# A change to a kernel

A Trainium2 kernel in raw Bass. Each change is traced through the code before it is run; then its result is given, and at the end why.

## The inputs

From the reference program:

~~~python
D_MODEL = 1024
BATCH = 1
SEQ = 1024
DEPTH = 1
DEC_BATCH = 8
DEC_SEQ = 1
PAST_LEN = 4096
PAGE_SIZE = 128
R_HEADS = 8
R_HEAD = 64
D_R = R_HEADS * R_HEAD
W_LORA = 64
A_LORA = 64
D_SHIFT = 3 * D_R + W_LORA + A_LORA
RWKV_SPLITS = (D_R, 2 * D_R, 3 * D_R, 3 * D_R + W_LORA)
RWKV_GN_EPS = 64e-5
N_HEADS = 8
N_KV = 2
HEAD_DIM = 64
D_N = N_HEADS * HEAD_DIM
D_KV = N_KV * HEAD_DIM
CMP_LEN = 32
CMP_STRIDE = 16
CMP_RATIO = CMP_LEN // CMP_STRIDE
SEL_BLOCK = 64
SEL_RATIO = SEL_BLOCK // CMP_STRIDE
N_SELECT = 16
WINDOW = 512
Q_BLOCK = 128
N_BRANCH = 3
P_DIM = 256
NORM_EPS = 1e-6
IN_SIZES = (D_SHIFT, D_R, D_N, D_KV, D_KV, D_KV, D_KV, D_KV, D_KV, N_BRANCH * N_HEADS, D_N, 2 * D_MODEL)
IN_SPLITS = tuple(int(c) for c in np.cumsum(IN_SIZES)[:-1])
D_IN = sum(IN_SIZES)
kernel_name = 'hybrid_rwkv7_nsa_decode_step'
~~~

The reference program's inputs, by name, type and shape:

~~~text
x_prompt: float32 [1, 1024, 1024]
x_sample: float32 [8, 1, 1024]
cache_k_cmp: float32 [1, 320, 128, 2, 64]
cache_v_cmp: float32 [1, 320, 128, 2, 64]
cache_k_sel: float32 [1, 320, 128, 2, 64]
cache_v_sel: float32 [1, 320, 128, 2, 64]
cache_k_win: float32 [1, 8, 512, 2, 64]
cache_v_win: float32 [1, 8, 512, 2, 64]
state_wkv: float32 [1, 8, 8, 64, 64]
state_shift: float32 [1, 8, 1664]
page_table: int32 [8, 32]
p_prompt: float32 [1, 1, 1024, 256]
p_sample: float32 [1, 8, 1, 256]
norm_g: float32 [1, 1024]
w_in: float32 [1, 1024, 6040]
rwkv_mu: float32 [1, 1664]
rwkv_w0: float32 [1, 512]
rwkv_wB: float32 [1, 64, 512]
rwkv_a0: float32 [1, 512]
rwkv_aB: float32 [1, 64, 512]
rwkv_k_k: float32 [1, 512]
rwkv_k_a: float32 [1, 512]
rwkv_r_k: float32 [1, 8, 64]
rwkv_ln_w: float32 [1, 512]
rwkv_ln_b: float32 [1, 512]
cmp_w1: float32 [1, 2, 2, 16, 64, 64]
cmp_b1: float32 [1, 2, 64]
cmp_w2: float32 [1, 2, 64, 64]
proj_r: float32 [1, 512, 1024]
proj_n: float32 [1, 512, 1024]
w_out: float32 [1, 1024, 1024]
w_pe: float32 [1, 256, 1024]
pe_norm_g: float32 [1, 1024]
w_pg: float32 [1, 1024, 1024]
final_norm_g: float32 [1024]
~~~

## The kernel

This version passes the check below. Parts that the changes do not touch are left out, as marked.

~~~python
from contextlib import ExitStack
import concourse.bass as bass
from concourse import mybir
F32 = mybir.dt.float32
I32 = mybir.dt.int32
ALU = mybir.AluOpType
ACT = mybir.ActivationFunctionType
AX = mybir.AxisListType
P = 128
D = 1024
KC = D // P
NP = 1024
NB = 8
NT = NP // P
TT = NP + NB
CG = TT // 3
HD = 64
DR = 512
NPAIR = DR // P
ZT = (3 * DR + 128) // P
# ... lines 21 to 25 left out
OFF_MGR = OFF_ZGN + DR
# ... lines 27 to 29 left out
NORM_EPS = 1e-6
GN_EPS = 64e-5
KAPPA = 0.6065306597126334
V_NG, V_MU, V_W0, V_A0, V_KK, V_KA, V_RK, V_LW, V_LB, V_B1 = 0, 8, 21, 25, 29, 33, 37, 41, 45, 49
NV = 51
# ... lines 35 to 38 left out
        self.eng, self.sem, self.n = eng, sem, 0
# ... lines 40 to 44 left out
class Stage(ExitStack):
# ... lines 46 to 48 left out
    def sem(self, name):
        self.sems.append(self.nc.alloc_semaphore(name))
        return self.sems[-1]
# ... lines 52 to 57 left out
class Stores:
    def __init__(self, sem):
        self.sem, self.n = sem, 0
    def __call__(self, dma):
        self.n += 1
        dma.then_inc(self.sem, 16)
    def wait(self, eng):
        eng.wait_ge(self.sem, 16 * self.n)
def bc(ap, axis, n):
    a = ap.unsqueeze(axis)
# ... lines 68 to 208 stand in the diff
        return ctx.enter_context(nc.sbuf_tensor(name, shape, F32))
    S, T = sb("s_state", [NR, HD, HD]), sb("s_term", [NR, HD, HD])
    vt = sb("s_vec_t", [4 * NB, 6, P])
    v = sb("s_vec", [NR, 6, HD])
    lw, lb = sb("s_lw", [NR, HD]), sb("s_lb", [NR, HD])
    sa, out, dup = sb("s_sa", [NR, HD]), sb("s_out", [NR, HD]), sb("s_dup", [NR, 2, HD])
    mean, var, sq = sb("s_mean", [NR, 1]), sb("s_var", [NR, 1]), sb("s_sq", [NR, HD])
    in_s, vt_ps, vt_o, v_out, v_in, od, sqd, root, dps, dupd, dvd = (ctx.sem(n) for n in (
        "in_state", "sv_turned", "sv_copied", "sv_stored", "sv_loaded", "rs_order", "rs_sq", "rs_root", "rs_turned",
        "rs_dup", "rs_dve"))
# ... lines 219 to 221 left out
    def load(sp):
        sp.dma_start(S[:], x.state_wkv[0].rearrange("b h i j -> (b h) i j")).then_inc(in_s, 16)
        for b in range(NB):
            for dst, src in ((lw, x.rwkv_ln_w), (lb, x.rwkv_ln_b)):
                sp.dma_start(dst[b * 8:(b + 1) * 8, :], src[0].rearrange("(h n) -> h n", n=HD)).then_inc(in_s, 16)
    def turn(pe):
        for a in range(6):
            last = nc.tensor.transpose(k.ps[0:4 * NB, 4 + a // 4, (a % 4) * P:(a % 4 + 1) * P],
                                       k.svT[:, a, :, :].rearrange("p b q -> p (b q)"), k.ident[:])
        last.then_inc(vt_ps, 1)
    def copy(act):
        act.wait_ge(vt_ps, 1)
        nc.scalar.activation(vt[:, 0:4, :], k.ps[0:4 * NB, 4, :].rearrange("p (a n) -> p a n", n=P), ACT.Copy).then_inc(vt_o, 1)
        nc.scalar.activation(vt[:, 4:6, :], k.ps[0:4 * NB, 5, 0:256].rearrange("p (a n) -> p a n", n=P), ACT.Copy).then_inc(vt_o, 1)
# ... lines 236 to 240 left out
    def compute(dve):
        order = Order(dve, od)
# ... lines 243 to 266 left out
        order(nc.vector.scalar_tensor_tensor(out=out[:], in0=out[:], scalar=var[:, 0:1], in1=lw[:], op0=ALU.mult,
                                             op1=ALU.mult))
# ... lines 269 to 271 left out
        for q in range(2):
            h = slice(q * HD, (q + 1) * HD)
            src = k.ps[h, 6, 0:NR].rearrange("p (b t q) -> p q t b", b=NB, q=2)
            order(nc.vector.tensor_tensor(k.bon_s[h], src[:, q], k.bon_s[h], ALU.add))
        order(nc.vector.tensor_tensor(k.zgr[:, :, NP:TT], k.bon_s[:], k.zgr[:, :, NP:TT], ALU.mult))
    def root_(act):
        act.wait_ge(sqd, 1)
        nc.scalar.activation(var[:], var[:], ACT.Sqrt).then_inc(root, 1)
    def turn_back(pe):
        pe.wait_ge(dupd, 2)
        nc.tensor.transpose(k.ps[:, 6, 0:NR], dup[:].rearrange("p a n -> p (a n)"), k.ident[0:NR, 0:NR]).then_inc(dps, 1)
# ... lines 283 to 285 left out
    one.load, one.turn, one.copy, one.spread, one.compute = load, turn, copy, spread, compute
    one.root, one.turn_back, one.store = root_, turn_back, store
    return one
def project_tokens(nc, k, x, o):
    half, quarter = KVW // 2, KVW // 4
    with Stage(nc) as ctx:
        w = ctx.enter_context(nc.sbuf_tensor("w_kv", [P, KC, KVW], F32))
        in_w = [ctx.sem(f"in_wkv{c}") for c in range(KC)]
        summed = ctx.sem("kv_summed")
        out_a = ctx.sem("kv_by_act")
        in_cw, in_dist = ctx.sem("in_cmp_w"), ctx.sem("in_dist")
        one = sample_step(nc, k, x, o, ctx)
        block = ctx.enter_context(nc.Block())
        @block.sync
        def _(sp):
            one.load(sp)
            for c in range(KC):
                sp.dma_start(w[:, c, :], x.w_in[0, c * P:(c + 1) * P, OFF_KV:OFF_KV + KVW]).then_inc(in_w[c], 16)
# ... lines 304 to 309 left out
            sp.wait_ge(out_a, 2 * NT + 4)
            flat = "a t g d -> (a t) (g d)"
            for n, dst in enumerate((o.pk_cmp, o.pv_cmp, o.pk_sel, o.pv_sel, o.pk_win, o.pv_win)):
                lo = 0 if n < 4 else NT // 2
# ... lines 314 to 325 left out
        def _(pe):
            one.turn(pe)
            for i in range(NT):
                for h in range(2):
                    u = 2 * i + h
                    if u >= 4:
                        pe.wait_ge(out_a, u - 3)
                    for c in range(KC):
                        if i == 0 and h == 0:
                            pe.wait_ge(in_w[c], 16)
                        last = nc.tensor.matmul(k.ps[:, u % 4, 0:half], k.xnT[:, c, i * P:(i + 1) * P],
                                                w[:, c, h * half:(h + 1) * half], start=(c == 0), stop=(c == KC - 1))
                    last.then_inc(summed, 1)
# ... lines 339 to 342 left out
            last.then_inc(summed, 1)
            one.turn_back(pe)
        @block.scalar
        def _(act):
            one.copy(act)
            for u in range(2 * NT):
                i, h = u // 2, u % 2
                act.wait_ge(summed, u + 1)
                nc.scalar.activation(k.kvtok[:, i, h * half:(h + 1) * half], k.ps[:, u % 4, 0:half], ACT.Copy).then_inc(out_a, 1)
            act.wait_ge(summed, 2 * NT + 1)
            for t in range(4):
                nc.scalar.activation(k.kvtok[0:NB, NT, t * quarter:(t + 1) * quarter], k.ps[32 * t:32 * t + NB, 7, 0:quarter],
                                     ACT.Copy).then_inc(out_a, 1)
            one.root(act)
        @block.vector
        def _(dve):
            one.compute(dve)
# ... lines 360 to 394 left out
    return {n: np.ascontiguousarray(a, dtype=np.float32) for n, a in t.items()}
def load_tables(nc, k, x, names):
    with Stage(nc) as ctx:
        in_tab = ctx.sem(f"in_tables_{names[0]}")
        block = ctx.enter_context(nc.Block())
        @block.sync
        def _(sp):
            for n in names:
                sp.dma_start(k.tab[n][:], x.tab[n]).then_inc(in_tab, 16)
# ... lines 404 to 420 stand in the diff
        saved, last_t, last_o = ctx.sem("z_saved"), ctx.sem("z_last_turned"), ctx.sem("z_last_copied")
# ... lines 422 to 456 stand in the diff
                    last.then_inc(st_t, 1)
            pe.wait_ge(saved, ZT)
            for t in range(ZT):
                last = nc.tensor.transpose(k.ps[0:NB + 1, t // 4, (t % 4) * P:(t % 4 + 1) * P], zlast[:, t, :],
                                           k.ident[:])
# ... lines 462 to 474 stand in the diff
                nc.scalar.activation(last_rows[:, b * 512:b * 512 + n], k.ps[0:NB + 1, b, 0:n],
                                     ACT.Copy).then_inc(last_o, 1)
# ... lines 477 to 495 stand in the diff
                dve.wait_ge(saved, t + 1)
                dve.wait_ge(diffed, 3 * t + 3)
                nc.vector.scalar_tensor_tensor(out=k.zT[:, t, :], in0=d[:, t % ring, :],
                                               scalar=k.vec[:, V_MU + t:V_MU + t + 1], in1=k.zT[:, t, :],
                                               op0=ALU.mult, op1=ALU.add).then_inc(mixed, 1)
LEVELS = (2, 4, 8, 16, 32)
NU = 2 * NPAIR
HT = NP // 2
SIDE_TILES = 3 * NPAIR
# ... lines 505 to 519 left out
def rwkv_prompt(nc, k, x, o):
    with Stage(nc) as ctx:
        w, s = Named(), Named()
        def sb(name, shape):
            return ctx.enter_context(nc.sbuf_tensor(name, shape, F32))
# ... lines 525 to 532 left out
        w.xc, w.sq = sb("rw_xc", [P, HT]), sb("rw_sq", [P, HT])
# ... lines 534 to 546 left out
        (s.l, s.u, s.gk, s.ta, s.tv, s.tb, s.tk, s.y, s.t, s.x, s.wq, s.mn, s.mnr, s.step, s.o, s.st, s.side) = (
            ctx.sem(f"rw_{n}_ps") for n in ("l", "u", "gk", "ta", "tv", "tb", "tk", "y", "t", "x", "wq", "mn", "mnr", "step", "o",
                                            "state", "side"))
        (s.sgw, s.sga, s.ksqd, s.eid, s.end, s.endsd, s.exd, s.sqd, s.rnroot, s.rsroot) = (ctx.sem(f"rw_{n}_done") for n in (
            "sig_w", "sig_a", "k_squared", "ei", "en", "ends", "ex", "o_squared", "k_root", "o_root"))
        (s.a_out, s.v_out, s.b_out, s.k_out, s.y_out, s.xt_out, s.wq_out, s.o_out, s.side_out) = (
            ctx.sem(f"rw_{n}_out") for n in ("a", "v", "b", "k", "y", "xt", "wq", "o", "side"))
# ... lines 554 to 556 left out
        (s.lm, s.xu, s.gbr, s.x0, s.gka, s.t_out, s.x_out, s.mnr_out, s.s_out, s.st_out) = (
            ctx.sem(f"rw_{n}_out") for n in ("lm", "xu", "gbr", "x0", "gk", "t1", "x", "mnr", "s", "st"))
# ... lines 559 to 561 left out
        block = ctx.enter_context(nc.Block())
# ... lines 563 to 572 left out
        def col(n, m):
# ... lines 574 to 860 left out
        def _(act):
            copied = [0]
            def side_copies(m, slot):
                for g in range(copied[0], side_at(m, slot + 1) // KC):
# ... lines 865 to 872 left out
                    nc.scalar.activation(k.zT[:, 4 * t + p, c * CG:(c + 1) * CG], k.ps[:, SIDE_BANKS[g % 2], 0:CG],
                                         ACT.Identity if t == 2 else ACT.Silu,
                                         scale=k.tab["q_scale"][:, p:p + 1] if t == 2 else 1.0).then_inc(s.side_out, 1)
# ... lines 876 to 916 left out
            def turned(dst, bank):
# ... lines 918 to 1250 left out
def turn_rows(nc, k):
    slots = (0, 1, 2, 4)
    with Stage(nc) as ctx:
        turned, out_a, out_v, gated = ctx.sem("rows_turned"), ctx.sem("rows_by_act"), ctx.sem("rows_by_dve"), ctx.sem("gates")
        block = ctx.enter_context(nc.Block())
# ... lines 1256 to 1270 left out
        def _(act):
            for u in range(0, 8, 2):
                act.wait_ge(turned, u + 1)
                nc.scalar.activation(k.kT[:, u // 2, 0:512], k.ps[:, u % 4, :], ACT.Copy).then_inc(out_a, 1)
            nc.scalar.activation(k.gates[:], k.kvtok[:, 0:NT, 6 * P:KVW], ACT.Sigmoid).then_inc(gated, 1)
            nc.scalar.activation(k.gate_s[:], k.kvtok[0:NB, NT, 6 * P:KVW], ACT.Sigmoid).then_inc(gated, 1)
            nc.scalar.activation(k.row_s[:], k.kvtok[0:NB, NT, 0:6 * P], ACT.Copy).then_inc(gated, 1)
        @block.vector
        def _(dve):
            for u in range(1, 8, 2):
                dve.wait_ge(turned, u + 1)
                nc.vector.tensor_copy(k.kT[:, u // 2, 512:1024], k.ps[:, u % 4, :]).then_inc(out_v, 1)
            dve.wait_ge(turned, 9)
            nc.vector.tensor_copy(k.rowT_s[:], k.ps[:, 4, 0:4 * NB].rearrange("p (a b) -> p a b", b=NB)).then_inc(out_v, 1)
            nc.vector.tensor_tensor(k.q_s[:], k.qT[:, :, NP:TT], bc(k.tab["q_unscale"][:], 2, NB), ALU.mult).then_inc(out_v, 1)
            dve.wait_ge(gated, 1)
            nc.vector.tensor_scalar(k.gates[:, 0, 0:8], k.gates[:, 0, 0:8], k.tab["seen"][:, 0:1], None, ALU.mult).then_inc(out_v, 1)
# ... lines 1288 to 1299 left out
def compress_prompt(nc, k, x):
    nch = NP // 16
    with Stage(nc) as ctx:
        w1, w2 = k.cw1, k.cw2
        first = ctx.enter_context(nc.sbuf_tensor("p_first", [HD, 2, 2, NCMP], F32))
        hid = ctx.enter_context(nc.sbuf_tensor("p_hid", [HD, 2, 2, NCMP], F32))
        conv, fd, hd_, sd, outp, od = (ctx.sem(n) for n in (
            "cmp_conv", "cmp_first", "cmp_hidden", "cmp_silu", "cmp_out_ps", "cmp_out"))
        block = ctx.enter_context(nc.Block())
# ... lines 1309 to 1326 left out
        def _(act):
            act.wait_ge(conv, 1)
            for kv in range(2):
                nc.scalar.activation(first[:, kv, :, :], k.ps[0:HD, 0:2, kv * nch:kv * nch + NCMP], ACT.Identity,
                                     bias=k.vec[0:HD, V_B1 + kv:V_B1 + kv + 1]).then_inc(fd, 1)
            act.wait_ge(hd_, 2)
            nc.scalar.activation(hid[:], hid[:], ACT.Silu).then_inc(sd, 1)
            act.wait_ge(outp, 1)
            nc.scalar.activation(k.kcT[:], k.ps[:, 2, 0:NCMP], ACT.Copy).then_inc(od, 1)
            nc.scalar.activation(k.vc[:], k.ps[0:NCMP, 3, 0:P], ACT.Copy).then_inc(od, 1)
        @block.vector
        def _(dve):
            dve.wait_ge(fd, 2)
            for kv in range(2):
                nc.vector.tensor_tensor(hid[:, kv, :, :], k.ps[HD:P, 0:2, kv * nch + 1:(kv + 1) * nch],
                                        first[:, kv, :, :], ALU.add).then_inc(hd_, 1)
W_SEL, W_WIN, W_CMP = NP, 640, 120
# ... lines 1344 to 1381 left out
        self.place, self.freed, live, at = {}, {}, [], 0
# ... lines 1383 to 1416 left out
def attend_prompt(nc, k, x):
    plan = PromptPlan()
    NPT = AT_SLOTS
    with Stage(nc) as ctx:
        def sb(name, shape):
            return ctx.enter_context(nc.sbuf_tensor(name, shape, F32))
# ... lines 1423 to 1429 left out
        block = ctx.enter_context(nc.Block())
# ... lines 1431 to 1446 left out
        def _(sp):
            k.stores.wait(sp)
# ... lines 1449 to 1528 left out
        def _(dve):
# ... lines 1530 to 1561 left out
            for kind, u in plan.events:
# ... lines 1563 to 1567 left out
                elif kind == "T" and u % 2 == 1:
                    to, src = copied(u)
# ... lines 1570 to 1582 left out
        def _(pool):
            for n in range(plan.N):
                j, i = n // NT, AT_ORDER[n % NT]
                pool.wait_ge(coef, n + 1)
                for br in (1, 2, 0):
                    for g in range(2):
                        at, gate = column(n, br, g), 8 * br + 4 * g + j
                        every = region(n, br, g, 0, plan.width(n, br))
                        nc.gpsimd.tensor_scalar(every, every, ls[:, at:at + 1], k.gates[:, i, gate:gate + 1], ALU.mult,
                                                ALU.mult).then_inc(scaled, 1)
# ... lines 1593 to 1598 left out
def compress_sample(nc, k, x):
    ring, units = 4, [(b, kv) for b in range(NB) for kv in range(2)]
    with Stage(nc) as ctx:
        def sb(name, shape, dt=F32):
            return ctx.enter_context(nc.sbuf_tensor(name, shape, dt))
# ... lines 1604 to 1612 left out
        prep, pt_ps, ix_ps, idx_ok, qz, tr, ta, tv, conv, fd, hd, sd, w2p, w2o, scd, sco = (ctx.sem(n) for n in (
            "sc_prep", "pages_turned", "pages_spread", "idx_ready", "q_spread", "c_turned", "c_by_act", "c_by_dve",
            "c_conv", "c_first", "c_hidden", "c_silu", "c_w2", "c_w2_out", "c_scored", "c_scores_out"))
        block = ctx.enter_context(nc.Block())
        rows = [c[0].rearrange("n (q j) g d -> (n q) (j g d)", j=16) for c in (x.cache_k_cmp, x.cache_v_cmp)]
        @block.sync
        def _(sp):
            sp.dma_start(pt_i[:], x.page_table).then_inc(in_pt, 16)
# ... lines 1621 to 1635 left out
        def _(pe):
# ... lines 1637 to 1644 left out
            def turn(v):
# ... lines 1646 to 1701 left out
        def _(act):
            for v in range(-1, len(units) + 1):
# ... lines 1704 to 1712 left out
                if 0 <= v < len(units):
# ... lines 1714 to 1717 left out
                    nc.scalar.activation(first[:, v % 2], k.ps[0:HD, 4:6, 0:255], ACT.Identity,
                                         bias=k.vec[0:HD, V_B1 + kv:V_B1 + kv + 1]).then_inc(fd, 1)
# ... lines 1720 to 1766 left out
def column_softmax(nc, k, name, s, extra=None):
    m, C = s.shape[0], s.shape[1]
    e = NB if extra is not None else 0
    with Stage(nc) as ctx:
# ... lines 1771 to 1774 left out
        lowd, turned, spread, dgd, shifted, expd, sums, od = (ctx.sem(f"{name}_{n}") for n in (
            "low_done", "low_turned", "low_spread", "diag_done", "shifted", "exped", "sums_ps", "order"))
        block = ctx.enter_context(nc.Block())
# ... lines 1778 to 1794 left out
        def _(act):
            act.wait_ge(shifted, 1)
            nc.scalar.activation(s, s, ACT.Exp, scale=-1.0).then_inc(expd, 1)
            if e:
                act.wait_ge(shifted, 2)
                nc.scalar.activation(extra, extra, ACT.Exp, scale=-1.0).then_inc(expd, 1)
# ... lines 1801 to 1817 left out
class MergeGates:
    def __init__(self, nc, k, x, ctx, name, first, last, banks, place=None):
        self.nc, self.k, self.first, self.banks, self.total = nc, k, first, banks, 3 * (last - first)
        self.w = place if place is not None else ctx.enter_context(nc.sbuf_tensor(f"w_{name}", [P, 2, KC, P], F32))
        self.in_w = [ctx.sem(f"in_w_{name}{n}") for n in range(2)]
        self.summed, self.copied = ctx.sem(f"{name}_summed"), ctx.sem(f"{name}_sigmoid")
        self.rows = x.w_in[0].rearrange("(c p) n -> p c n", p=P)
    def load(self, sp):
        for n in range(self.total // 3):
            if n >= 2:
                sp.wait_ge(self.summed, 3 * (n - 1))
            lo = OFF_MGR + (self.first + n) * P
# ... lines 1830 to 1849 left out
MG_SELECT, MG_SCORE = 2, 6
def select_blocks(nc, k, x):
    NBG, NBLK = 2 * NB, 64
    with Stage(nc) as ctx:
        def sb(name, shape):
            return ctx.enter_context(nc.sbuf_tensor(name, shape, F32))
# ... lines 1856 to 1863 left out
        block = ctx.enter_context(nc.Block())
        mg = MergeGates(nc, k, x, ctx, "mg_select", 0, MG_SELECT, (0, 1, 2, 7))
        @block.sync
        def _(sp):
            sp.dma_start(tie[:], x.tab["tie_mask"]).then_inc(in_t, 16)
            mg.load(sp)
        @block.scalar
        def _(act):
            mg.copies(act, 0, mg.total)
# ... lines 1873 to 1921 left out
def score_sample(nc, k, x):
    ring, NBG = 4, 2 * NB
    with Stage(nc) as ctx:
# ... lines 1925 to 1931 left out
        block = ctx.enter_context(nc.Block())
        k_rows, v_rows = (c[0].rearrange("n (q r) g d -> (n q) (r g d)", r=8) for c in (x.cache_k_sel, x.cache_v_sel))
        steps = [("win", b) for b in range(NB)] + [("sel", n) for n in range(NBG)]
        place = k.mT[:, MG_SCORE:KC, :].rearrange("p a t -> p (a t)")[:, 0:2 * D].rearrange("p (r c n) -> p r c n", r=2, n=P)
# ... lines 1936 to 1939 left out
        def _(sp):
            sp.dma_start(kw[:], x.cache_k_win[0].rearrange("b (p r) g d -> p b (r g d)", r=4)).then_inc(in_kw, 16)
            sp.dma_start(k.vw[:], x.cache_v_win[0].rearrange("b (p r) g d -> p b (r g d)", r=4)).then_inc(in_vw, 16)
            mg.load(sp)
            sp.wait_ge(in_vw, 16)
        @block.gpsimd
        def _(pool):
            def gather(dst, src, n, sem):
                pool.indirect_dma_start(out=dst, out_offset=None, in_=src,
                                        in_offset=bass.IndirectOffsetOnAxis(ap=k.sel_idx[:, n:n + 1], axis=0)).then_inc(sem, 16)
            for n in range(NBG):
                if n >= ring:
                    pool.wait_ge(tr, NB + 2 * (n - ring + 1))
                gather(kt[:, n % ring, :], k_rows, n, in_k[n % ring])
            for n in range(VRING):
                gather(k.vs[:, n, :], v_rows, n, in_v)
            pool.wait_ge(in_v, 16 * VRING)
# ... lines 1957 to 2059 left out
        block = ctx.enter_context(nc.Block())
# ... lines 2061 to 2063 left out
        def _(sp):
            mg.load(sp)
        @block.scalar
        def _(act):
            mg.copies(act, 0, mg.total)
        @block.gpsimd
        def _(pool):
            for n in range(VRING, 2 * NB):
                pool.wait_ge(used, n - VRING + 1)
                pool.indirect_dma_start(out=k.vs[:, n % VRING, :], out_offset=None, in_=v_rows,
                                        in_offset=bass.IndirectOffsetOnAxis(ap=k.sel_idx[:, n:n + 1], axis=0)
                                        ).then_inc(in_v[n % VRING], 16)
# ... lines 2076 to 2117 left out
def merge_branches(nc, k, x):
    ring = 2
    with Stage(nc) as ctx:
# ... lines 2121 to 2124 left out
        in_w = [ctx.sem(f"in_wm{n}") for n in range(ring)]
        in_wo = ctx.sem("in_w_out")
        summed, sigd, termed, added = (ctx.sem(n) for n in ("m_summed", "m_sig", "m_terms", "m_added"))
        block = ctx.enter_context(nc.Block())
# ... lines 2129 to 2163 left out
        def _(act):
            for u in range(3 * KC):
                act.wait_ge(summed, u + 1)
                if u >= 2:
                    act.wait_ge(termed, 2 * (u - 1))
                nc.scalar.activation(sg[:, u % 2], k.ps[:, 4 * (u % 2) + 1, 0:CG], ACT.Sigmoid).then_inc(sigd, 1)
        @block.vector
        def _(dve):
            for u in range(3 * KC):
                dve.wait_ge(sigd, u + 1)
                if u >= 2:
                    dve.wait_ge(added, u - 1)
                gates = (k.mT[:, u // 3, u % 3 * CG:(u % 3 + 1) * CG], sg[:, u % 2, :])
                for n in range(2):
                    nc.vector.tensor_tensor(tt[:, u % 2, n, :], k.ps[:, 4 * (u % 2) + 2 + n, 0:CG], gates[n],
                                            ALU.mult).then_inc(termed, 1)
        @block.gpsimd
        def _(pool):
            for u in range(3 * KC):
                f, g = u // 3, u % 3
                pool.wait_ge(termed, 2 * (u + 1))
                nc.gpsimd.tensor_tensor(k.mT[:, f, g * CG:(g + 1) * CG], tt[:, u % 2, 0, :], tt[:, u % 2, 1, :],
                                        ALU.add).then_inc(added, 1)
def finish_tokens(nc, k, x, o):
    T = NT + 1
    with Stage(nc) as ctx:
        def sb(name, shape):
            return ctx.enter_context(nc.sbuf_tensor(name, shape, F32))
# ... lines 2192 to 2198 left out
        in_x = [ctx.sem(f"in_xr{n}") for n in range(2)]
# ... lines 2200 to 2204 left out
        block = ctx.enter_context(nc.Block())
        def rows(i):
# ... lines 2207 to 2212 left out
        def _(sp):
# ... lines 2214 to 2221 left out
            for i in range(T):
                if i >= 2:
                    sp.wait_ge(y0, i - 1)
                src = x.x_sample[:, 0, :] if i == NT else x.x_prompt[0, i * P:(i + 1) * P, :]
# ... lines 2226 to 2288 left out
        def _(act):
            for v in range(T):
# ... lines 2291 to 2294 left out
                nc.scalar.activation(hT[:, :, 0:m], k.ps[:, 2:4, :].rearrange("p b (c n) -> p (b c) n", n=P)[:, :, 0:m],
                                     ACT.Copy).then_inc(ht_out, 1)
# ... lines 2297 to 2299 left out
                nc.scalar.activation(junk[0:m], k.ps[0:m, 6:8, :].rearrange("p b n -> p (b n)"), ACT.Square,
                                     accum_out=ms[0:m, 0, v:v + 1]).then_inc(e_sq, 1)
                act.wait_ge(var, 2 * v + 1)
                nc.scalar.activation(ms[0:m, 0, v:v + 1], ms[0:m, 0, v:v + 1], ACT.Sqrt).then_inc(root, 1)
# ... lines 2304 to 2309 left out
                nc.scalar.activation(junk[0:m], y[0:m, v % 2, :], ACT.Square, accum_out=ms[0:m, 1, v:v + 1]).then_inc(y_sq, 1)
                act.wait_ge(var, 2 * v + 2)
                nc.scalar.activation(ms[0:m, 1, v:v + 1], ms[0:m, 1, v:v + 1], ACT.Sqrt).then_inc(root, 1)
        @block.gpsimd
        def _(pool):
            pool.wait_ge(in_g, 48)
            for v in range(T):
                m = rows(v)
                pool.wait_ge(gat, v + 1)
                nc.gpsimd.tensor_tensor(y[0:m, v % 2, :], y[0:m, v % 2, :], gpe[0:m], ALU.mult).then_inc(ge, 1)
                pool.wait_ge(ge, v + 1)
                nc.gpsimd.tensor_tensor(y[0:m, v % 2, :], y[0:m, v % 2, :], h[0:m, v % 2, :], ALU.add).then_inc(y0, 1)
        @block.vector
        def _(dve):
            def rstd(n, v):
                m = rows(v)
                a = ms[0:m, n, v:v + 1]
                nc.vector.tensor_scalar(a, a, 1.0 / D, NORM_EPS, ALU.mult, ALU.add).then_inc(var, 1)
                dve.wait_ge(root, 2 * v + n + 1)
                nc.vector.reciprocal(a, a).then_inc(rs, 1)
                dve.wait_ge(rs, 2 * v + n + 1)
                return a
            def summed(i):
                m = rows(i)
                dve.wait_ge(h_ps, i + 1)
                dve.wait_ge(in_x[i % 2], 16 * (i // 2 + 1))
# ... lines 2336 to 2343 left out
            nc.vector.tensor_copy(pT[:, :, NP:TT], k.ps[:, 4, 0:2 * NB].rearrange("p (a b) -> p a b", b=NB)).then_inc(p_o, 1)
# ... lines 2345 to 2360 left out
def hybrid_trunk(nc, tables, ins, outs):
    x, o = Named(), Named()
    x.tab = tables
    (x.x_prompt, x.x_sample, x.cache_k_cmp, x.cache_v_cmp, x.cache_k_sel, x.cache_v_sel, x.cache_k_win,
     x.cache_v_win, x.state_wkv, x.state_shift, x.page_table, x.p_prompt, x.p_sample, x.norm_g, x.w_in,
     x.rwkv_mu, x.rwkv_w0, x.rwkv_wB, x.rwkv_a0, x.rwkv_aB, x.rwkv_k_k, x.rwkv_k_a, x.rwkv_r_k,
     x.rwkv_ln_w, x.rwkv_ln_b, x.cmp_w1, x.cmp_b1, x.cmp_w2, x.proj_r, x.proj_n, x.w_out, x.w_pe,
# ... lines 2368 to 2370 left out
    with ExitStack() as ctx:
        k = Named()
        k.tab = {}
        def sb(name, shape, dt=F32):
            return ctx.enter_context(nc.sbuf_tensor(name, shape, dt))
        k.stores = Stores(ctx.enter_context(nc.semaphore("stored")))
        k.y_stored = [ctx.enter_context(nc.semaphore(f"y_stored{n}")) for n in range(2)]
        k.ps = ctx.enter_context(nc.psum_tensor("ps", [P, 8, 512], F32))
        k.ident = sb("ident", [P, P])
        k.ones = sb("ones", [P, P])
        k.bdones = sb("bdones", [P, P])
        k.bd64 = sb("bd64", [P, P])
        k.bdrk = sb("bdrk", [P, NPAIR, P])
        k.vec = sb("vec", [P, NV])
        k.omka = sb("omka", [P, NPAIR])
        early = ctx.enter_context(ExitStack())
        def sb(name, shape):
# ... lines 2388 to 2395 stand in the diff
        zT = k.zT = sb("zT", [P, ZT, TT])
        k.tab["seen"], k.tab["q_unscale"] = sb("seen", [P, 1]), sb("q_unscale", [P, NPAIR])
        k.zgr, k.zgn, k.qT = zT[:, 0:4, :], zT[:, 4:8, :], zT[:, 8:12, :]
# ... lines 2399 to 2405 stand in the diff
        k.rowT_s = sb("rowT_s", [P, 4, NB])
        k.q_s = sb("q_s", [P, NPAIR, NB])
        cmp_w = ExitStack()
        k.cw1 = cmp_w.enter_context(nc.sbuf_tensor("cmp_w1", [P, 2, 16, 2, HD], F32, side="right"))
        k.cw2 = cmp_w.enter_context(nc.sbuf_tensor("cmp_w2", [HD, 2, HD], F32, side="right"))
        with ExitStack() as pr:
            def psb(name, shape):
                return pr.enter_context(nc.sbuf_tensor(name, shape, F32))
            k.kvtok = psb("kvtok", [P, NT + 1, KVW])
            k.dist_sel, k.dist_near = zT[:, 12, 0:W_SEL], psb("dist_near", [P, W_WIN + W_CMP])
            project_tokens(nc, k, x, o)
            k.kT = psb("kT", [P, 4, NP])
# ... lines 2418 to 2423 left out
        with ExitStack() as sa:
            def ssb(name, shape, dt=F32):
                return sa.enter_context(nc.sbuf_tensor(name, shape, dt))
            tables = ("page_of", "mod8", "cmp_bias", "dup8", "slot_no", "block_pos", "slot_of", "own_row", "win_bias",
                      "sel_bias")
            for n in tables:
                k.tab[n] = ssb(n, list(x.tab[n].shape))
# ... lines 2431 to 2440 left out
            k.mT = ctx.enter_context(nc.sbuf_tensor("mT", [P, KC, TT], F32, side="right"))
# ... lines 2442 to 2476 left out
    for name, shape in _OUTS:
# ... lines 2478 to 2484 left out
~~~

## The check

Each version is built for the chip and then run in the instruction-level simulator with its race detector on. The run must end, and the outputs must be finite and agree with the reference within bounds. A version can fail by a data race, a semaphore race, a deadlock, NaN or inf, wrong values, a read of memory that it has not written, or a refusal by the build. The simulator fills memory that was never written with NaN and refuses most reads of bytes that still belong to an earlier tile.

## Change 1, to the kernel above

~~~diff
--- before.py
+++ after.py
@@ -68,141 +68,6 @@
     shape = list(a.shape)
     shape[axis] = n
     return a.broadcast_to(shape)
-def make_constants(nc, k, x):
-    with Stage(nc) as ctx:
-        rows = ctx.enter_context(nc.sbuf_tensor("vec_rows", [NV, P], F32))
-        in_vec = ctx.sem("in_vec")
-        zeroed = ctx.sem("const_zeroed")
-        made = ctx.sem("const_made")
-        vec_t = ctx.sem("vec_transposed")
-        vec_o = ctx.sem("vec_copied")
-        block = ctx.enter_context(nc.Block())
-        @block.gpsimd
-        def _(pool):
-            nc.gpsimd.memset(k.ident[:], 0.0).then_inc(zeroed, 1)
-            nc.gpsimd.memset(rows[:], 0.0).then_inc(zeroed, 1)
-            nc.gpsimd.memset(k.ones[:], 1.0).then_inc(zeroed, 1)
-            nc.gpsimd.memset(k.bdones[:], 0.0).then_inc(zeroed, 1)
-            pool.wait_ge(zeroed, 4)
-            nc.gpsimd.affine_select(out=k.ident[:], in_=k.ident[:], compare_op=ALU.not_equal, fill=1.0, base=0,
-                                    pattern=[[-1, P]], channel_multiplier=1).then_inc(made, 1)
-        @block.sync
-        def _(sp):
-            sp.wait_ge(zeroed, 4)
-            for col, src in ((V_NG, x.norm_g[0].rearrange("(a p) -> a p", p=P)),
-                             (V_MU, x.rwkv_mu[0].rearrange("(a p) -> a p", p=P)),
-                             (V_W0, x.rwkv_w0[0].rearrange("(a p) -> a p", p=P)),
-                             (V_A0, x.rwkv_a0[0].rearrange("(a p) -> a p", p=P)),
-                             (V_KK, x.rwkv_k_k[0].rearrange("(a p) -> a p", p=P)),
-                             (V_KA, x.rwkv_k_a[0].rearrange("(a p) -> a p", p=P)),
-                             (V_RK, x.rwkv_r_k[0].rearrange("(a b) p -> a (b p)", b=2)),
-                             (V_LW, x.rwkv_ln_w[0].rearrange("(a p) -> a p", p=P)),
-                             (V_LB, x.rwkv_ln_b[0].rearrange("(a p) -> a p", p=P)),
-                             (V_B1, x.cmp_b1[0])):
-                n, w = src.shape
-                sp.dma_start(rows[col:col + n, 0:w], src).then_inc(in_vec, 16)
-        @block.tensor
-        def _(pe):
-            pe.wait_ge(in_vec, 160)
-            pe.wait_ge(made, 3)
-            nc.tensor.transpose(k.ps[:, 0, 0:NV], rows[:], k.ident[0:NV, 0:NV]).then_inc(vec_t, 1)
-        @block.vector
-        def _(dve):
-            dve.wait_ge(zeroed, 4)
-            nc.vector.memset(k.bdones[0:HD, 0:HD], 1.0).then_inc(made, 1)
-            nc.vector.memset(k.bdones[HD:P, HD:P], 1.0).then_inc(made, 1)
-            dve.wait_ge(vec_t, 1)
-            nc.vector.tensor_copy(k.vec[:], k.ps[:, 0, 0:NV]).then_inc(vec_o, 1)
-            dve.wait_ge(vec_o, 1)
-            dve.wait_ge(made, 3)
-            nc.vector.tensor_scalar(k.bd64[:], k.bdones[:], 1.0 / HD, None, ALU.mult)
-            nc.vector.tensor_scalar(k.omka[:], k.vec[:, V_KA:V_KA + NPAIR], -1.0, 1.0, ALU.mult, ALU.add).then_inc(vec_o, 1)
-            dve.wait_ge(vec_o, 2)
-            for p in range(NPAIR):
-                nc.vector.tensor_scalar(k.bdrk[:, p, :], k.bdones[:], k.vec[:, V_RK + p:V_RK + p + 1], None,
-                                        ALU.mult).then_inc(vec_o, 1)
-            dve.wait_ge(vec_o, 2 + NPAIR)
-def norm_and_transpose(nc, k, x):
-    with Stage(nc) as ctx:
-        xt = ctx.enter_context(nc.sbuf_tensor("x_tok", [P, NT + 1, D], F32))
-        sq = ctx.enter_context(nc.sbuf_tensor("x_sq", [P, D], F32))
-        ss = ctx.enter_context(nc.sbuf_tensor("x_ss", [P, NT + 1], F32))
-        sd = ctx.enter_context(nc.sbuf_tensor("x_sd", [P, NT + 1], F32))
-        in_x = [ctx.sem(f"in_x{i}") for i in range(NT + 1)]
-        squared = ctx.sem("x_squared")
-        ms_done = ctx.sem("x_meansq")
-        rooted = ctx.sem("x_rooted")
-        rs_done = ctx.sem("x_rstd")
-        normed = ctx.sem("x_normed")
-        turned = ctx.sem("x_turned")
-        out_a = ctx.sem("xt_by_act")
-        out_v = ctx.sem("xt_by_dve")
-        block = ctx.enter_context(nc.Block())
-        groups = [(0, 4), (4, NT + 1)]
-        @block.sync
-        def _(sp):
-            for i in range(NT):
-                sp.dma_start(xt[:, i, :], x.x_prompt[0, i * P:(i + 1) * P, :]).then_inc(in_x[i], 16)
-            sp.dma_start(xt[0:NB, NT, :], x.x_sample[:, 0, :]).then_inc(in_x[NT], 16)
-        @block.gpsimd
-        def _(pool):
-            nc.gpsimd.memset(ss[:], 0.0).then_inc(ms_done, 1)
-        @block.scalar
-        def _(act):
-            act.wait_ge(ms_done, 1)
-            for n, (lo, hi) in enumerate(groups):
-                for i in range(lo, hi):
-                    m = NB if i == NT else P
-                    act.wait_ge(in_x[i], 16)
-                    if i:
-                        act.wait_ge(squared, i)
-                    nc.scalar.activation(sq[0:m, :], xt[0:m, i, :], ACT.Square,
-                                         accum_out=ss[0:m, i:i + 1]).then_inc(squared, 1)
-                act.wait_ge(ms_done, n + 2)
-                nc.scalar.activation(sd[:, lo:hi], sd[:, lo:hi], ACT.Sqrt).then_inc(rooted, 1)
-            for u in range(0, 17, 2):
-                act.wait_ge(turned, u + 1)
-                if u < 16:
-                    tg, kc = u // KC, u % KC
-                    nc.scalar.activation(k.xnT[:, kc, tg * 512:(tg + 1) * 512], k.ps[:, u % 4, :], ACT.Identity,
-                                         scale=k.vec[:, V_NG + kc:V_NG + kc + 1]).then_inc(out_a, 1)
-        @block.vector
-        def _(dve):
-            for n, (lo, hi) in enumerate(groups):
-                dve.wait_ge(squared, hi)
-                nc.vector.tensor_scalar(sd[:, lo:hi], ss[:, lo:hi], 1.0 / D, NORM_EPS, ALU.mult,
-                                        ALU.add).then_inc(ms_done, 1)
-                dve.wait_ge(rooted, n + 1)
-                nc.vector.reciprocal(sd[:, lo:hi], sd[:, lo:hi]).then_inc(rs_done, 1)
-                dve.wait_ge(rs_done, n + 1)
-                for i in range(lo, hi):
-                    m = NB if i == NT else P
-                    nc.vector.tensor_scalar(xt[0:m, i, :], xt[0:m, i, :], sd[0:m, i:i + 1], None,
-                                            ALU.mult).then_inc(normed, 1)
-            for u in range(1, 16, 2):
-                dve.wait_ge(turned, u + 1)
-                tg, kc = u // KC, u % KC
-                nc.vector.tensor_scalar(k.xnT[:, kc, tg * 512:(tg + 1) * 512], k.ps[:, u % 4, :],
-                                        k.vec[:, V_NG + kc:V_NG + kc + 1], None, ALU.mult).then_inc(out_v, 1)
-            dve.wait_ge(turned, 17)
-            nc.vector.tensor_tensor(k.xnT[:, :, NP:TT], k.ps[:, 0, 0:KC * NB].rearrange("p (a b) -> p a b", b=NB),
-                                    bc(k.vec[:, V_NG:V_NG + KC], 2, NB), ALU.mult).then_inc(out_v, 1)
-        @block.tensor
-        def _(pe):
-            for u in range(16):
-                tg, kc = u // KC, u % KC
-                pe.wait_ge(normed, groups[tg][1])
-                if u >= 4:
-                    pe.wait_ge(out_v if u % 2 else out_a, (u - 4) // 2 + 1)
-                for t in range(4):
-                    last = nc.tensor.transpose(k.ps[:, u % 4, t * P:(t + 1) * P],
-                                               xt[:, tg * 4 + t, kc * P:(kc + 1) * P], k.ident[:])
-                last.then_inc(turned, 1)
-            pe.wait_ge(out_a, 7)
-            for kc in range(KC):
-                last = nc.tensor.transpose(k.ps[:, 0, kc * NB:(kc + 1) * NB], xt[0:NB, NT, kc * P:(kc + 1) * P],
-                                           k.ident[0:NB, 0:NB])
-            last.then_inc(turned, 1)
 def sample_step(nc, k, x, o, ctx):
     NR = NB * 8
     def sb(name, shape):
@@ -404,17 +269,29 @@
             sp.wait_ge(in_tab, 16 * len(names))
 RW_TABLES = ("ident2", "upper1", "lower", "level_mask", "gmask", "chunk_mask", "q_scale")
 EARLY_TABLES = RW_TABLES + ("seen", "q_unscale")
-def project_shifted(nc, k, x, o):
+Z_FIRST = 4
+def project_input(nc, k, x, o):
     ring, w_ring = 4, 4
+    order = ([(n, g) for g in range(3) for n in range(Z_FIRST)] + [(n, g) for n in range(Z_FIRST, ZT) for g in range(3)])
+    place = {ng: u for u, ng in enumerate(order)}
+    done_at = [1 + max(place[n, g] for g in range(3)) for n in range(ZT)]
     with Stage(nc) as ctx:
         def sb(name, shape):
             return ctx.enter_context(nc.sbuf_tensor(name, shape, F32))
+        rows = sb("vec_rows", [NV, P])
+        xt, sq = sb("x_tok", [P, NT + 1, D]), sb("x_sq", [P, D])
+        ss, sd, eps = sb("x_ss", [P, NT + 1]), sb("x_sd", [P, NT + 1]), sb("x_eps", [P, 1])
         w = sb("w_z", [P, w_ring, KC, P])
         st_rows = sb("shift_rows", [NB, ZT * P])
         st = sb("shift_T", [P, ZT, NB])
         zlast = sb("z_last", [P, ZT, NB + 1])
         last_rows = sb("last_rows", [NB + 1, ZT * P])
         d = sb("z_diff", [P, ring, TT])
+        in_vec, zeroed, made, vec_t, vec_o = (ctx.sem(n) for n in (
+            "in_vec", "const_zeroed", "const_made", "vec_transposed", "vec_copied"))
+        in_x = [ctx.sem(f"in_x{i}") for i in range(NT + 1)]
+        squared, rooted, rs_done, normed, turned, out_a, out_v = (ctx.sem(n) for n in (
+            "x_squared", "x_rooted", "x_rstd", "x_normed", "x_turned", "xt_by_act", "xt_by_dve"))
         in_w = [ctx.sem(f"in_w_z{n}") for n in range(w_ring)]
         in_st, st_t, st_o, in_tabs = ctx.sem("in_shift"), ctx.sem("shift_turned"), ctx.sem("shift_copied"), ctx.sem("in_rw_tabs")
         summed, copied = ctx.sem("z_summed"), ctx.sem("z_copied")
@@ -422,35 +299,91 @@
         diffed, mixed, lora_in = ctx.sem("z_diffed"), ctx.sem("z_mixed"), ctx.sem("tanh_done")
         block = ctx.enter_context(nc.Block())
         w_rows = x.w_in[0].rearrange("(c p) n -> p c n", p=P)
+        def tokens(i):
+            return NB if i == NT else P
         @block.sync
         def _(sp):
-            for n in range(ZT):
+            def weights(n):
                 if n >= w_ring:
-                    sp.wait_ge(summed, 3 * (n - w_ring + 1))
+                    sp.wait_ge(summed, done_at[n - w_ring])
                 sp.dma_start(w[:, n % w_ring], w_rows[:, :, n * P:(n + 1) * P]).then_inc(in_w[n % w_ring], 16)
-                if n == w_ring - 1:
-                    sp.dma_start(st_rows[:], x.state_shift[0]).then_inc(in_st, 16)
-                    for name in EARLY_TABLES:
-                        sp.dma_start(k.tab[name][:], x.tab[name]).then_inc(in_tabs, 16)
+            for i in range(3):
+                sp.dma_start(xt[:, i, :], x.x_prompt[0, i * P:(i + 1) * P, :]).then_inc(in_x[i], 16)
+            weights(0)
+            for i in range(3, NT):
+                sp.dma_start(xt[:, i, :], x.x_prompt[0, i * P:(i + 1) * P, :]).then_inc(in_x[i], 16)
+                if i in (4, 6):
+                    weights(i // 2 - 1)
+            sp.dma_start(xt[0:NB, NT, :], x.x_sample[:, 0, :]).then_inc(in_x[NT], 16)
+            weights(3)
+            sp.dma_start(st_rows[:], x.state_shift[0]).then_inc(in_st, 16)
+            for name in EARLY_TABLES:
+                sp.dma_start(k.tab[name][:], x.tab[name]).then_inc(in_tabs, 16)
+            for n in range(w_ring, ZT):
+                weights(n)
             sp.wait_ge(in_tabs, 16 * len(EARLY_TABLES))
             sp.wait_ge(last_o, 4)
             k.stores(sp.dma_start(o.p_shift[0], last_rows[0:1, :]))
             k.stores(sp.dma_start(o.s_shift[0], last_rows[1:NB + 1, :]))
             k.stores.wait(sp)
+        @block.gpsimd
+        def _(pool):
+            nc.gpsimd.memset(rows[:], 0.0).then_inc(zeroed, 1)
+            nc.gpsimd.memset(k.ident[:], 0.0).then_inc(zeroed, 1)
+            nc.gpsimd.memset(k.bdones[:], 0.0).then_inc(zeroed, 1)
+            nc.gpsimd.memset(eps[:], NORM_EPS).then_inc(zeroed, 1)
+            nc.gpsimd.memset(k.ones[:], 1.0).then_inc(zeroed, 1)
+            pool.wait_ge(zeroed, 5)
+            nc.gpsimd.affine_select(out=k.ident[:], in_=k.ident[:], compare_op=ALU.not_equal, fill=1.0, base=0,
+                                    pattern=[[-1, P]], channel_multiplier=1).then_inc(made, 1)
+            pool.wait_ge(st_o, 1)
+            for t in range(ZT):
+                if t >= ring:
+                    pool.wait_ge(mixed, t - ring + 1)
+                pool.wait_ge(copied, done_at[t])
+                s = d[:, t % ring, :]
+                nc.gpsimd.tensor_scalar(s[:, 0:1], k.zT[:, t, 0:1], -1.0, None, ALU.mult).then_inc(diffed, 1)
+                nc.gpsimd.tensor_tensor(s[:, 1:NP], k.zT[:, t, 0:NP - 1], k.zT[:, t, 1:NP], ALU.subtract).then_inc(diffed, 1)
+                nc.gpsimd.tensor_tensor(s[:, NP:TT], st[:, t, :], k.zT[:, t, NP:TT], ALU.subtract).then_inc(diffed, 1)
         @block.tensor
         def _(pe):
-            for n in range(ZT):
-                pe.wait_ge(in_w[n % w_ring], 16 * (n // w_ring + 1))
-                for g in range(3):
-                    u = 3 * n + g
-                    if u >= 6:
-                        pe.wait_ge(copied, u - 5)
-                    for c in range(KC):
-                        last = nc.tensor.matmul(k.ps[:, u % 6, 0:CG], w[:, n % w_ring, c, :],
-                                                k.xnT[:, c, g * CG:(g + 1) * CG], start=(c == 0), stop=(c == KC - 1))
-                    last.then_inc(summed, 1)
-                if n == 0:
+            def turn(i):
+                pe.wait_ge(normed, i + 1)
+                m = tokens(i)
+                for b in range(2):
+                    if i:
+                        pe.wait_ge(out_v if b else out_a, i)
+                    for c in range(4):
+                        kc = 4 * b + c
+                        last = nc.tensor.transpose(k.ps[:, 6 + b, c * P:c * P + m], xt[0:m, i, kc * P:(kc + 1) * P],
+                                                   k.ident[0:m, 0:m])
+                    last.then_inc(turned, 1)
+            def product(u):
+                n, g = order[u]
+                if g == 0 or u >= 3 * Z_FIRST:
+                    pe.wait_ge(in_w[n % w_ring], 16 * (n // w_ring + 1))
+                last_tile = min(NT, ((g + 1) * CG - 1) // P)
+                pe.wait_ge(out_a, last_tile + 1)
+                pe.wait_ge(out_v, last_tile + 1)
+                if u >= 6:
+                    pe.wait_ge(copied, u - 5)
+                for c in range(KC):
+                    last = nc.tensor.matmul(k.ps[:, u % 6, 0:CG], w[:, n % w_ring, c, :], k.xnT[:, c, g * CG:(g + 1) * CG],
+                                            start=(c == 0), stop=(c == KC - 1))
+                last.then_inc(summed, 1)
+            pe.wait_ge(in_vec, 160)
+            pe.wait_ge(made, 1)
+            nc.tensor.transpose(k.ps[:, 0, 0:NV], rows[:], k.ident[0:NV, 0:NV]).then_inc(vec_t, 1)
+            for i in range(3):
+                turn(i)
+            pe.wait_ge(vec_o, 1)
+            for u in range(len(order)):
+                product(u)
+                if u + 3 <= NT:
+                    turn(u + 3)
+                if u == NT:
                     pe.wait_ge(in_st, 16)
+                    pe.wait_ge(out_v, NT + 1)
                     for t in range(ZT):
                         last = nc.tensor.transpose(k.ps[:, 7, t * NB:(t + 1) * NB], st_rows[:, t * P:(t + 1) * P],
                                                    k.ident[0:NB, 0:NB])
@@ -462,13 +395,47 @@
             last.then_inc(last_t, 1)
         @block.scalar
         def _(act):
-            for n in range(ZT):
-                for g in range(3):
-                    u = 3 * n + g
-                    act.wait_ge(summed, u + 1)
-                    nc.scalar.activation(k.zT[:, n, g * CG:(g + 1) * CG], k.ps[:, u % 6, 0:CG], ACT.Copy).then_inc(copied, 1)
-                act.wait_ge(copied, 3 * (n + 1))
-                nc.scalar.activation(zlast[:, n, :], k.zT[:, n, NP - 1:TT], ACT.Copy).then_inc(saved, 1)
+            act.wait_ge(zeroed, 1)
+            for col, src in ((V_NG, x.norm_g[0].rearrange("(a p) -> a p", p=P)),
+                             (V_MU, x.rwkv_mu[0].rearrange("(a p) -> a p", p=P)),
+                             (V_W0, x.rwkv_w0[0].rearrange("(a p) -> a p", p=P)),
+                             (V_A0, x.rwkv_a0[0].rearrange("(a p) -> a p", p=P)),
+                             (V_KK, x.rwkv_k_k[0].rearrange("(a p) -> a p", p=P)),
+                             (V_KA, x.rwkv_k_a[0].rearrange("(a p) -> a p", p=P)),
+                             (V_RK, x.rwkv_r_k[0].rearrange("(a b) p -> a (b p)", b=2)),
+                             (V_LW, x.rwkv_ln_w[0].rearrange("(a p) -> a p", p=P)),
+                             (V_LB, x.rwkv_ln_b[0].rearrange("(a p) -> a p", p=P)),
+                             (V_B1, x.cmp_b1[0])):
+                n, width = src.shape
+                act.dma_start(rows[col:col + n, 0:width], src).then_inc(in_vec, 16)
+            def turned_out(i):
+                m = tokens(i)
+                if i == 0:
+                    act.wait_ge(vec_o, 1)
+                act.wait_ge(turned, 2 * i + 1)
+                for c in range(4):
+                    last = nc.scalar.activation(k.xnT[:, c, i * P:i * P + m], k.ps[:, 6, c * P:c * P + m], ACT.Identity,
+                                                scale=k.vec[:, V_NG + c:V_NG + c + 1])
+                last.then_inc(out_a, 1)
+            act.wait_ge(zeroed, 5)
+            for i in range(NT + 1):
+                m = tokens(i)
+                act.wait_ge(in_x[i], 16)
+                if i:
+                    act.wait_ge(squared, i)
+                nc.scalar.activation(sq[0:m, :], xt[0:m, i, :], ACT.Square, accum_out=ss[0:m, i:i + 1]).then_inc(squared, 1)
+                act.wait_ge(squared, i + 1)
+                nc.scalar.activation(sd[0:m, i:i + 1], ss[0:m, i:i + 1], ACT.Sqrt, bias=eps[0:m], scale=1.0 / D).then_inc(rooted, 1)
+                if i >= 2:
+                    turned_out(i - 2)
+            for i in (NT - 1, NT):
+                turned_out(i)
+            for u, (n, g) in enumerate(order):
+                act.wait_ge(summed, u + 1)
+                nc.scalar.activation(k.zT[:, n, g * CG:(g + 1) * CG], k.ps[:, u % 6, 0:CG], ACT.Copy).then_inc(copied, 1)
+                if g == 2:
+                    act.wait_ge(copied, u + 1)
+                    nc.scalar.activation(zlast[:, n, :], k.zT[:, n, NP - 1:TT], ACT.Copy).then_inc(saved, 1)
             act.wait_ge(last_t, 1)
             for b in range(4):
                 n = min(4, ZT - 4 * b) * P
@@ -477,19 +444,36 @@
             act.wait_ge(mixed, ZT)
             nc.scalar.activation(k.zT[0:HD, ZT - 1, :], k.zT[0:HD, ZT - 1, :], ACT.Tanh).then_inc(lora_in, 1)
             act.wait_ge(lora_in, 1)
-        @block.gpsimd
-        def _(pool):
-            pool.wait_ge(st_o, 1)
-            for t in range(ZT):
-                if t >= ring:
-                    pool.wait_ge(mixed, t - ring + 1)
-                pool.wait_ge(copied, 3 * (t + 1))
-                s = d[:, t % ring, :]
-                nc.gpsimd.tensor_scalar(s[:, 0:1], k.zT[:, t, 0:1], -1.0, None, ALU.mult).then_inc(diffed, 1)
-                nc.gpsimd.tensor_tensor(s[:, 1:NP], k.zT[:, t, 0:NP - 1], k.zT[:, t, 1:NP], ALU.subtract).then_inc(diffed, 1)
-                nc.gpsimd.tensor_tensor(s[:, NP:TT], st[:, t, :], k.zT[:, t, NP:TT], ALU.subtract).then_inc(diffed, 1)
         @block.vector
         def _(dve):
+            dve.wait_ge(zeroed, 5)
+            nc.vector.memset(k.bdones[0:HD, 0:HD], 1.0).then_inc(made, 1)
+            nc.vector.memset(k.bdones[HD:P, HD:P], 1.0).then_inc(made, 1)
+            dve.wait_ge(vec_t, 1)
+            nc.vector.tensor_copy(k.vec[:], k.ps[:, 0, 0:NV]).then_inc(vec_o, 1)
+            def turned_out(i):
+                m = tokens(i)
+                dve.wait_ge(turned, 2 * i + 2)
+                for c in range(4):
+                    last = nc.vector.tensor_scalar(k.xnT[:, 4 + c, i * P:i * P + m], k.ps[:, 7, c * P:c * P + m],
+                                                   k.vec[:, V_NG + 4 + c:V_NG + 5 + c], None, ALU.mult)
+                last.then_inc(out_v, 1)
+            dve.wait_ge(vec_o, 1)
+            for i in range(NT + 1):
+                m = tokens(i)
+                dve.wait_ge(rooted, i + 1)
+                nc.vector.reciprocal(sd[0:m, i:i + 1], sd[0:m, i:i + 1]).then_inc(rs_done, 1)
+                dve.wait_ge(rs_done, i + 1)
+                nc.vector.tensor_scalar(xt[0:m, i, :], xt[0:m, i, :], sd[0:m, i:i + 1], None, ALU.mult).then_inc(normed, 1)
+                if i:
+                    turned_out(i - 1)
+            turned_out(NT)
+            nc.vector.tensor_scalar(k.omka[:], k.vec[:, V_KA:V_KA + NPAIR], -1.0, 1.0, ALU.mult, ALU.add).then_inc(vec_o, 1)
+            dve.wait_ge(made, 3)
+            nc.vector.tensor_scalar(k.bd64[:], k.bdones[:], 1.0 / HD, None, ALU.mult).then_inc(vec_o, 1)
+            for p in range(NPAIR):
+                nc.vector.tensor_scalar(k.bdrk[:, p, :], k.bdones[:], k.vec[:, V_RK + p:V_RK + p + 1], None,
+                                        ALU.mult).then_inc(vec_o, 1)
             dve.wait_ge(st_t, 1)
             nc.vector.tensor_copy(st[:], k.ps[:, 7, 0:ZT * NB].rearrange("p (a b) -> p a b", b=NB)).then_inc(st_o, 1)
             for t in range(ZT):
@@ -2388,8 +2372,6 @@
             return early.enter_context(nc.sbuf_tensor(name, shape, F32))
         k.mT = None
         k.xnT = sb("xnT", [P, KC, TT])
-        make_constants(nc, k, x)
-        norm_and_transpose(nc, k, x)
         k.svT = sb("svec", [P, 6, NB, NPAIR])
         k.bon_s = sb("bon_s", [P, NPAIR, NB])
         k.wkv = sb("wkv", [HD, 8, HD])
@@ -2399,7 +2381,7 @@
         with ExitStack() as rw:
             for n in RW_TABLES:
                 k.tab[n] = rw.enter_context(nc.sbuf_tensor(n, list(x.tab[n].shape), F32))
-            project_shifted(nc, k, x, o)
+            project_input(nc, k, x, o)
             rwkv_prompt(nc, k, x, o)
         k.gate_s = sb("gate_s", [NB, 24])
         k.row_s = sb("row_s", [NB, 6 * P])
~~~

### Trace

1. The hunks in order.
 - `make_constants` and `norm_and_transpose` are removed. With them go `made >= 3` on the PE, `out_a >= 7`, and the memset of `ss`.
 - `project_input` replaces `project_shifted`. One Stage now holds `rows`, `xt`, `sq`, `ss`, `sd`, `eps`, `w`, `st_rows`, `st`, `zlast`, `last_rows` and `d`.
 - The sync queue interleaves x tiles with weights, using `done_at`.
 - Pool does five memsets (`zeroed`), one `affine_select` (`made`), then the differences (`diffed`).
 - PE: vector transpose in bank 0, tile transposes in banks 6 and 7, products in banks 0-5, shift transposes in bank 7.
 - ACT issues ten parameter DMAs, the squares, the roots, and copies from bank 6.
 - DVE writes `bdones` (`made`), `vec`, reciprocals, scaled tiles, copies from bank 7, and the constants.
 - The call sites change to match.

2. Product order. `order` is 12 entries with g outer and n in 0..3 (u = 0-3 for g=0, 4-7 for g=1, 8-11 for g=2), then n-major from u=12. So `done_at` is 9, 10, 11, 12 for n = 0..3 and 15 for n=4, up to 39 for n=12. Does `weights(4)` overwrite slot 0 too early? It waits `summed >= 9`, and u=8 is (0, g=2), the last reader of slot 0. Product 12 then waits `in_w[0] >= 32`. At u = 1-3 the wait is on slots 1-3 at 16, and u = 4-11 reuse loaded slots. Closed.

3. `xnT` before products. For g=0, `last_tile = 343 // 128 = 2`, so `out_a` and `out_v >= 3`. For g=1, 687 // 128 = 5, so 6. For g=2, min(8, 8), so 9. Turns 0-2 come before product 0, and `turn(u + 3)` follows product u. Product 4 needs tile 5, turned after product 2; product 8 needs tile 8, turned after product 5. No cycle on the PE queue itself.

4. Deadlock across ACT and DVE. ACT at tile i does square and root first, then `turned_out(i - 2)`. DVE at tile i normalises, then does `turned_out(i - 1)`.
 - `turn(3)` follows product 0, which needs out counts of 3. ACT gives the third at i=4, DVE at i=3, after `normed` has reached 4. `turn(3)` needs `normed >= 4`, which is present.
 - Middle trip: `turn(5)` needs `normed >= 6`, hence `rooted` 6, which ACT issues at i=5 before `turned_out(3)`. DVE reaches tile 5 after `turned_out(3)`, which needs only `turn(3)`.
 - End: product 6 waits `copied >= 1`. ACT starts those copies after `turned_out(8)`, and `turn(8)` was issued after product 5.
 The loops close without a cycle.

5. PSUM banks. `turn(i)` waits `out_a` and `out_v >= i` before refilling banks 6 and 7. Bank 0 holds the vector transpose; DVE copies it (`vec_o` 1), and `pe.wait_ge(vec_o, 1)` stands before product 0. At u=8 the shift transposes go to bank 7 after `out_v >= 9`, when DVE has read the last tile. Product u reuses bank u % 6 after `copied >= u - 5`. The `zlast` transposes to banks 0-3 wait `saved >= 13`, after all 39 copies. No bank conflict appears.

6. Unwritten bytes. `ss` has lost its memset. ACT now reads `ss[0:m, i:i + 1]` only where `accum_out` has just written, with `act.wait_ge(squared, i + 1)` between. For the sample tile m=8 throughout. `eps` is memset and ACT waits `zeroed >= 5`; as `bias` it is a [m, 1] operand, legal for ACTIVATE. `sd` is written by ACT before DVE's `reciprocal`, with `rooted >= i + 1`. In-place scaling of `xt` follows `rooted`, after the square read. Closed.

7. `rows`: Pool's first memset raises `zeroed` to 1, and ACT waits 1 before its DMAs. Can another increment satisfy that 1? All five come from Pool, and `rows` is the first. The Trainium skill's GPSIMD page says each core starts N+1 only after its share of N, so an instruction's eight shares cannot all finish before its predecessor's. The PE wants `in_vec >= 160`, the total of ten DMAs. Closed.

8. `ident`. Pool: `affine_select(out=k.ident[:], ...)` does `made` +1 after `pool.wait_ge(zeroed, 5)`. DVE: after `dve.wait_ge(zeroed, 5)`, two `bdones` memsets each do `.then_inc(made, 1)`. PE: `pe.wait_ge(made, 1)`, then `nc.tensor.transpose(k.ps[:, 0, 0:NV], rows[:], k.ident[0:NV, 0:NV])`. Is the first increment bound to be the `affine_select`'s?
 Both engines are released by the same value of `zeroed`, and nothing orders Pool against DVE after that. The first `bdones` memset can raise `made` to 1 while `affine_select` is still rewriting `ident`. The removed PE wait was `made >= 3`, the full total of all three producers; the new wait takes any one of them.

9. Does another PE wait order `ident`? `in_vec >= 160` follows only `zeroed >= 1`, which is before the `affine_select`. The later `normed` and `vec_o` waits follow the transpose. `turn` also reads `ident`, with `normed` coming from DVE through ACT's `zeroed >= 5`. DVE's `made >= 3` stands only after all its `turned_out` calls. So no wait names the `affine_select` before the read. The ten DMAs are likely to take longer than the select, but that is timing and not an order. The suspicion stands.

10. Remaining constants. `bd64` follows `made >= 3`, the total, so it is ordered after both memsets. `omka` and `bdrk` read `vec` after `vec_o >= 1`. Pool's `copied >= done_at[t]` covers all three g parts of tile t. DVE's mix waits `saved >= t + 1` and `diffed >= 3t + 3`. Those close.

11. Space. The Stage totals 512 + 36864 + 4096 + 36 + 36 + 4 + 16384 + 6656 + 416 + 468 + 6656 + 16512 = 88640 bytes. With `zT` 53664 and `xnT` 33024 that is 175328, and the visible constants add about 7 KiB. About 30 KiB is left below 208 KiB for the tables, whose shapes are left out; no refusal can be shown.

12. Weighing. Step 8 is the only fault, and it sits at the first PE instruction of the kernel. The same event has two faces: a wait for 1 that increments from two unordered engines can meet, and behind it an unordered read of `ident`. The semaphore ambiguity is the cause and is met at the wait, before the read; the values would most likely come out right in the simulator's timing. The forecast is a semaphore race on `made`, with a reported data race on `ident` as the alternative.

Verdict before the run: it fails with a semaphore race (chance of passing: 6 in 100).

### Result

The version failed with a semaphore race.

~~~text
SemaphoreRace: PE (I-175) waits for semaphore $105 const_made >= 1, which can be met by DVE (I-976) (incremented it to 1) and also by Pool (I-106) (incremented it to 3): on hardware the wait may pass after either.
~~~

## Trying a fix

Step 8 found this: I-175 is PE's `made >= 1` wait, I-976 a DVE `bdones` memset bringing `const_made` to 1, and I-106 Pool's `affine_select`, bringing it to 3. The repair must make PE count the select; waiting for the full 3 does so without another semaphore.

~~~diff
--- before.py
+++ after.py
@@ -373,5 +373,5 @@
                 last.then_inc(summed, 1)
             pe.wait_ge(in_vec, 160)
-            pe.wait_ge(made, 1)
+            pe.wait_ge(made, 3)
             nc.tensor.transpose(k.ps[:, 0, 0:NV], rows[:], k.ident[0:NV, 0:NV]).then_inc(vec_t, 1)
             for i in range(3):
~~~

Three increments of `made` exist, one from Pool and two from DVE, so a wait for 3 can pass only after all of them and orders `ident` before every PE transpose. Neither producer waits for PE before its increments: both need only `zeroed >= 5`, so no cycle arises. No space changes. `zeroed >= 1` draws on Pool alone. The remaining risk is a later fault that this early stop hid, in the product order or in space. Chance of passing: 88 in 100.

The patched version passed the check.

The pass confirms that waiting for all three increments of `made` removes the race, and no fault hidden behind it showed; the patched version was not run on a chip. The patch cures the fault. The PE now also waits for two `bdones` memsets that its transpose does not read, as it did before the change. A semaphore raised by the `affine_select` alone would be another place to mend.

## Why change 1 failed

The deciding rule follows from how a wait for at least a count works. Where every increment is of 1, as on `made`, an increment that the wait did not count is safe only when it is ordered after the wait or after the increments that were counted. Here it is ordered after neither.

Before the change, `pe.wait_ge(made, 3)` in `make_constants` protected the same read.

A run on a chip could read `ident` unfinished: `in_vec >= 160` does not order the transpose after the `affine_select`, so slow DMAs would only make that unlikely.

The trace in hindsight. Steps 8 and 9 decided it, and both hold. Step 8 set the lowered wait against all the producers and the removed one. Step 9 rightly refused to count the ten DMAs as an order; how long they take was a guess.

A recount of the numbers agrees: `done_at` runs 9, 10, 11, 12, 15 up to 39, the last tiles are 2, 5 and 8, and the Stage adds up to 88640 bytes.

The patched version keeps the rest of `project_input`. Its build settles the doubt on space (step 11, which rested on left-out table shapes), and its pass in the simulator those on deadlock, banks and the dropped memset of `ss`. The unordered read of `k.ident`, the alternative in step 12, is closed by the same wait.

To carry over. When a wait asks for less than the full total of a semaphore, list every instruction that increments it. Check that the increments that the wait counts include the awaited producer's, and that each other one is ordered after the wait or after the counted ones; otherwise wait for the full total, add the missing order, or give the awaited producer its own semaphore.
